# A change to a kernel

A Trainium2 kernel in Tile. Each change is traced through the code before it is run; then its result is given, and at the end why.

## The inputs

From the reference program:

~~~python
D_MODEL = 1024
BATCH = 1
SEQ = 512
DEPTH = 2
MEM_LEN = 256
HEAD_DIM = 64
N_CONV_GROUPS = 6
CONV_CH = N_CONV_GROUPS * HEAD_DIM
CONV_WIDTH = 31
N_Q_HEADS = 6
N_KV_HEADS = 2
SWA_Q = N_Q_HEADS * HEAD_DIM
SWA_KV = N_KV_HEADS * HEAD_DIM
WINDOW = 128
BLOCK = 128
N_MEM_HEADS = 4
MEM_W = N_MEM_HEADS * HEAD_DIM
D_MIX = CONV_CH + SWA_Q + MEM_W
D_IN = 2 * CONV_CH + SWA_Q + 2 * SWA_KV + MEM_W
D_FF = 2816
ROPE_THETA = 10000.0
EPS = 1e-6
kernel_name = "hymba_style_conformer_swa_memory_macaron"
_drawn_inputs = setup_inputs
def setup_inputs(seed: int = 0) -> dict:
    key = jax.random.key(seed)
    ks = iter(jax.random.split(key, 32))
    f32 = jnp.float32
    def w(shape, fan_in):
        return jax.random.normal(next(ks), shape, f32) * (fan_in ** -0.5)
    def gain(shape):
        return 1.0 + 0.02 * jax.random.normal(next(ks), shape, f32)
    def bias(shape):
        return 0.02 * jax.random.normal(next(ks), shape, f32)
    L = DEPTH
    x = jax.random.normal(next(ks), (BATCH, SEQ, D_MODEL), f32)
    mem = jax.random.normal(next(ks), (BATCH, MEM_LEN, D_MODEL), f32)
    positions = jnp.broadcast_to(jnp.arange(SEQ, dtype=jnp.int32)[None, :], (BATCH, SEQ))
    return {
        "x": x,
        "mem": mem,
        "positions": positions,
        "ffn1_norm": gain((L, D_MODEL)),
        "ffn1_w1": w((L, D_MODEL, D_FF), D_MODEL),
        "ffn1_w3": w((L, D_MODEL, D_FF), D_MODEL),
        "ffn1_w2": w((L, D_FF, D_MODEL), D_FF),
        "mix_norm": gain((L, D_MODEL)),
        "w_in": w((L, D_MODEL, D_IN), D_MODEL),
        "conv_w": w((L, CONV_WIDTH, CONV_CH), CONV_WIDTH),
        "conv_b": bias((L, CONV_CH)),
        "conv_ln_g": gain((L, CONV_CH)),
        "conv_ln_b": bias((L, CONV_CH)),
        "swa_q_norm": gain((L, HEAD_DIM)),
        "swa_k_norm": gain((L, HEAD_DIM)),
        "swa_sinks": jax.random.normal(next(ks), (L, N_Q_HEADS), f32),
        "mem_norm": gain((L, D_MODEL)),
        "w_mem_kv": w((L, D_MODEL, 2 * MEM_W), D_MODEL),
        "mem_q_norm": gain((L, HEAD_DIM)),
        "mem_k_norm": gain((L, HEAD_DIM)),
        "w_out": w((L, D_MIX, D_MODEL), D_MIX),
        "ffn2_norm": gain((L, D_MODEL)),
        "ffn2_w1": w((L, D_MODEL, D_FF), D_MODEL),
        "ffn2_w3": w((L, D_MODEL, D_FF), D_MODEL),
        "ffn2_w2": w((L, D_FF, D_MODEL), D_FF),
        "final_norm": gain((L, D_MODEL)),
    }
def setup_inputs(seed=0):
    import zlib
    import numpy as np
    out = dict(_drawn_inputs(seed))
    spreads = {}
    factors = {'ffn1_norm': 4.298,
     'mix_norm': 4.484,
     'conv_ln_g': 4.572,
     'conv_ln_b': 5.1,
     'swa_q_norm': 8.0,
     'swa_k_norm': 8.0,
     'swa_sinks': 27.8,
     'mem_norm': 8.0,
     'mem_q_norm': 8.0,
     'mem_k_norm': 8.0,
     'ffn2_norm': 5.182,
     'conv_b': 2.765}
    for name, (base, spread) in spreads.items():
        noise = np.random.default_rng([zlib.crc32(name.encode()), seed]).standard_normal(out[name].shape)
        drawn = base * np.exp(spread * noise) if base else spread * noise
        out[name] = __import__('jax').numpy.asarray(drawn.astype(out[name].dtype))
    for name, factor in factors.items():
        out[name] = (out[name] * factor).astype(out[name].dtype)
    return out
~~~

## The kernel

This version passes the check below. Lines that stand in the diff are not repeated here, as marked.

~~~python
import math
from contextlib import ExitStack
import numpy as np
import concourse.bass as bass
import concourse.tile as tile
from concourse import mybir
from concourse._compat import with_exitstack
F32 = mybir.dt.float32
F32R = mybir.dt.float32r
I32 = mybir.dt.int32
AF = mybir.ActivationFunctionType
ALU = mybir.AluOpType
AX = mybir.AxisListType
ALL = slice(None)
P = 128
D = 1024
S = 512
L = 2
MEM = 256
KD = D // P
NT = S // P
FF = 2816
NF = FF // P
QUARTERS = ((0, 6), (6, 6), (12, 5), (17, 5))
CC = 3
TAPS = 31
PAD = TAPS - 1
CCH = 384
NH = 6
NM = 4
HD = 64
EPS = 1e-6
NEG = -1e30
HEADS = (0, 3, 1, 4, 2, 5)
N_FFN1, N_MIX, N_FFN2, N_FIN, N_MEM = range(5)
UNIT = 1024
NC_SMALL = CC * TAPS + 3 * CC
# ... lines 38 to 43 stand in the diff
def parts(v):
    a = cut(v, 12)
    b = cut(v - a, 12)
    return a, b, float(np.float32(v - a - b))
@with_exitstack
def trunk(ctx: ExitStack, tc: tile.TileContext, xT, memT, pos, w1a, w3a, w2a, w1b, w3b, w2b,
          wconv, wqk, wvm, wmem, wout, gains, small, rows, consts, out):
    nc = tc.nc
    V, G, A, T = nc.vector, nc.gpsimd, nc.scalar, nc.tensor
    const = ctx.enter_context(tc.tile_pool(name="const", bufs=1))
# ... lines 54 to 60 stand in the diff
    def mm():
# ... lines 62 to 71 stand in the diff
    gn = const.tile([P, L, 5, KD], F32, name="gn")
    G.dma_start(gn, gains)
    cst = const.tile([P, P + 256 + 32], F32, name="cst")
    G.dma_start(cst, consts)
    ident = cst[:, 0:P]
    mask = cst[:, P : P + 256]
    invf = cst[:, P + 256 : P + 288]
    par = const.tile([P, L, NC_SMALL], F32, name="par")
    G.dma_start(par, small)
    rw = const.tile([P, L, ROW], F32, name="rw")
    G.dma_start(rw, rows)
    posi = const.tile([P, NT], I32, name="posi")
    G.dma_start(posi, pos)
    onesq = const.tile([P, P], F32, name="onesq")
    V.memset(onesq, 1.0)
    nhalf = const.tile([P, 8], F32, name="nhalf")
    V.memset(nhalf, -0.5)
    ypad = const.tile([P, CC, PAD + S], F32, name="ypad")
    G.memset(ypad[:, :, 0:PAD], 0.0)
    onec = onesq[:, 0:1]
    nsink = const.tile([P, L, NH], F32, name="nsink")
    V.tensor_scalar(out=nsink, in0=rw[:, :, 4 * HD : 4 * HD + NH], scalar1=-1.0, scalar2=None, op0=ALU.mult)
    def split(hi, lo, x, on):
        A.activation(hi, x, AF.Copy)
        on.tensor_tensor(out=lo, in0=x, in1=hi.bitcast(F32), op=ALU.subtract)
    def split_scaled(hi, lo, x, col):
        A.activation(hi, x, AF.Copy, scale=col)
        V.scalar_tensor_tensor(out=lo, in0=x, scalar=col, in1=hi.bitcast(F32), op0=ALU.mult, op1=ALU.subtract)
    def raw_tile(src, cols):
        raw = wst.tile([P, UNIT], F32, tag="raw", name="raw", bufs=3)
        nc.sync.dma_start(raw[:, 0:cols], src)
        return raw
    def pair():
        return (wst.tile([P, UNIT], F32R, tag="whi", name="whi"), wst.tile([P, UNIT], F32R, tag="wlo", name="wlo"))
    def weights(src, cols, on):
        raw = raw_tile(src, cols)
        hi, lo = pair()
        split(hi[:, 0:cols], lo[:, 0:cols], raw[:, 0:cols], on)
        return hi, lo
    def mm3(ps, a, b, first, last):
        T.matmul(ps, a[0], b[0], start=first, stop=False)
        T.matmul(ps, a[0], b[1], start=False, stop=False)
        T.matmul(ps, a[1], b[0], start=False, stop=last)
    def at(p, *idx):
        return tuple(x[idx] for x in p)
    def blk(k, n=P):
        return slice(k * n, (k + 1) * n)
    def project(ps, w, x):
        for k in range(KD):
            mm3(ps, at(w, ALL, blk(k)), at(x, ALL, k, ALL), k == 0, k == KD - 1)
    def rsq(v, n):
        r = sm(n, f"rsq{n}")
        G.tensor_tensor(out=r, in0=v, in1=nhalf[:, 0:n], op=ALU.pow)
        return r
    def col_sums(acc, n):
        ss = bank([P, 4], "po")
        for t in range(n):
            T.matmul(ss[:, t : t + 1], acc[:, blk(t)], onec, start=True, stop=True)
        return ss
    def rms_cols(acc, n, width):
        ss = col_sums(acc, n)
        v = sm(n, f"ms{n}")
# ... lines 134 to 140 stand in the diff
        T.matmul(pr, onesq, dg.rearrange("p t q -> p (t q)"), start=True, stop=True)
        R = res.tile([P, S], F32, tag=tag, name=tag)
        A.activation(R, pr, AF.Copy)
# ... lines 144 to 158 stand in the diff
        return (res.tile([P, KD, S], F32R, tag="xhi", name="xhi"), res.tile([P, KD, S], F32R, tag="xlo", name="xlo"))
    class Next:
        def __init__(self, gain, *stats):
            self.x, self.gain, self.stats = operand(), gain, stats
        def __call__(self, d):
            split_scaled(self.x[0][:, d, :], self.x[1][:, d, :], h[:, d, :], self.gain[:, d : d + 1])
            for s, scale in self.stats:
                s.add(h[:, d, :], 1.0 if scale is None else scale[:, d : d + 1])
    def ffn(l, w1, w3, w2, x, R, last, aside=None):
        def up(f):
            pp = []
            for w in (w1, w3):
# ... lines 171 to 181 stand in the diff
        g = {}
        for n, (f0, nf) in enumerate(QUARTERS):
            ahead = 1 if n + 1 < len(QUARTERS) else 0
            for f in range(f0, f0 + nf + ahead):
                if f not in g:
                    g[f] = up(f)
            for d in range(KD):
                w = weights(w2[l, d, :, f0 * P : (f0 + nf) * P], nf * P, V)
                ps = mm()
                for j in range(nf):
                    mm3(ps, at(w, ALL, blk(j)), g[f0 + j], j == 0, j == nf - 1)
                V.scalar_tensor_tensor(out=h[:, d, :], in0=ps, scalar=0.5, in1=h[:, d, :], op0=ALU.mult, op1=ALU.add)
                if not ahead:
# ... lines 195 to 202 stand in the diff
        a, a1, a0, k, r, q, z, ang = (x[:, blk(i)].rearrange("p (t e) -> p t e", t=NT) for x in (w1, w2) for i in range(4))
        def rnd(dst, src, mul):
            V.tensor_scalar(out=dst, in0=src, scalar1=mul, scalar2=MAGIC, op0=ALU.mult, op1=ALU.add)
            V.tensor_scalar(out=dst, in0=dst, scalar1=-MAGIC, scalar2=None, op0=ALU.add)
        def mad(dst, x, c, y):
            V.scalar_tensor_tensor(out=dst, in0=x, scalar=c, in1=y, op0=ALU.mult, op1=ALU.add)
        pf = sm(NT, "pf")
        V.tensor_copy(pf, posi)
        V.tensor_tensor(out=ang, in0=invf.unsqueeze(1).to_broadcast(n), in1=pf.unsqueeze(2).to_broadcast(n), op=ALU.mult)
        C = parts(PI2)
        rnd(a, ang, 1.0 / 4096)
        mad(r, a, -4096.0, ang)
        rnd(a1, a, 1.0 / 1024)
        mad(a0, a1, -1024.0, a)
        rnd(k, r, 1.0 / PI2)
        for c in C:
            mad(r, k, -c, r)
        for x, unit in ((a0, 4096.0), (a1, 4096.0 * 1024.0)):
            Q = parts(math.fmod(unit, PI2))
            rnd(k, x, math.fmod(unit, PI2) / PI2)
            V.tensor_scalar(out=q, in0=x, scalar1=Q[0], scalar2=None, op0=ALU.mult)
            mad(q, k, -C[0], q)
            for i in (1, 2):
                V.tensor_scalar(out=z, in0=x, scalar1=Q[i], scalar2=None, op0=ALU.mult)
                mad(z, k, -C[i], z)
                V.tensor_tensor(out=q, in0=q, in1=z, op=ALU.add)
            V.tensor_tensor(out=r, in0=r, in1=q, op=ALU.add)
        def fold(dst, shift):
            V.tensor_scalar(out=dst, in0=r, scalar1=shift, scalar2=None, op0=ALU.add)
            rnd(k, dst, 1.0 / PI2)
            for c in C:
                mad(dst, k, -c, dst)
# ... lines 235 to 244 stand in the diff
    vn = res.tile([P, NT, P], F32, name="vn")
    mz = res.tile([P, 2, 2, MEM], F32, name="mz")
    for i in range(2):
        G.memset(kz[blk(1 - i, HD), i, :], 0.0)
        G.memset(mz[blk(1 - i, HD), :, i, :], 0.0)
    mvn = res.tile([P, 2, 256], F32, name="mvn")
    cv = res.tile([P, CC, S], F32, name="cv")
# ... lines 252 to 270 stand in the diff
            T.transpose(pt[:, c, :], src[:, blk(c)], ident)
# ... lines 272 to 282 stand in the diff
            pp = []
            for i in range(2):
# ... lines 285 to 328 stand in the diff
                             accum_out=den[:, n : n + 1])
            pt = bank([P, 2, 2, P], "pt")
# ... lines 331 to 344 stand in the diff
                T.transpose(pt[:, c, :], z[:, blk(c)], ident)
            for c in range(c1 - c0):
                hi, lo = at(y[CC + c0 + c], ALL, blk(b))
                split(hi, lo, pt[:, c, :], V)
# ... lines 349 to 355 stand in the diff
                T.matmul(ps[:, :, 0:W], qT[:, c, blk(b)], kz[:, :, b0 * P : b0 * P + W], start=True, stop=True)
                for i in range(2):
                    n = 2 * c + i
                    V.tensor_tensor_reduce(out=ps[:, i, 0:W], in0=ps[:, i, 0:W], in1=mask[:, 256 - W : 256], scale=1.0,
                                           scalar=nsink[:, l, n : n + 1], op0=ALU.add, op1=ALU.min, accum_out=nm[:, n : n + 1])
                weighted(c, nk, ps, nm, den, lambda j, i: vn[:, b0 + j, blk(i, HD)], po)
            V.tensor_tensor(out=es, in0=sink, in1=nm, op=ALU.add)
            A.activation(es, es, AF.Exp)
            V.tensor_tensor(out=den, in0=den, in1=es, op=ALU.add)
# ... lines 365 to 371 stand in the diff
                T.matmul(ps, qmT[:, c, blk(b)], mz[:, c], start=True, stop=True)
                V.tensor_reduce(out=nm[:, 2 * c : 2 * c + 2], in_=ps, axis=AX.X, op=ALU.min)
# ... lines 374 to 436 stand in the diff
            ps = (mm, mm, *(lambda t=t: bank([P, S], t) for t in ("sc", "sc", "pt", "pt", "po", "po")))[d]()
            for n in range(5):
                mm3(ps, at(w, ALL, blk(n)), y[CC + n], n == 0, False)
            oo.append(ps)
        for d in range(KD):
            w = weights(wout[l, d, :, 0:CCH], CCH, G)
            for n in range(CC):
                mm3(oo[d], at(w, ALL, blk(n)), y[n], False, n == CC - 1)
            V.tensor_tensor(out=h[:, d, :], in0=oo[d], in1=h[:, d, :], op=ALU.add)
            last(d)
    st = Stat("st")
    nxt = Next(gn[:, 0, N_FFN1], (st, None))
    for d in range(KD):
        nxt(d)
    R = spread(rms_cols(st.acc, NT, D), "R")
    for l in range(L):
        x, st = nxt.x, Stat("st")
        nxt = None
        def into(gain, *stats):
            def last(d):
                nonlocal nxt
                if d == 0:
# ... lines 459 to 474 stand in the diff
        else:
            def last(d):
                st.add(h[:, d, :])
        ffn(l, w1b, w3b, w2b, nxt.x, R, last)
        rf = rms_cols(st.acc, NT, D)
        if st2:
            ss = col_sums(st2.acc, NT)
            v, r2 = sm(NT, "v2"), sm(NT, "r2")
            V.tensor_tensor(out=v, in0=rf, in1=rf, op=ALU.mult)
            V.tensor_tensor(out=v, in0=ss, in1=v, op=ALU.mult)
            V.tensor_scalar(out=v, in0=v, scalar1=1.0 / D, scalar2=EPS, op0=ALU.mult, op1=ALU.add)
            V.tensor_tensor(out=r2, in0=rsq(v, NT), in1=rf, op=ALU.mult)
            R = spread(r2, "R")
        RF = spread(rf, "RL")
        for d in range(KD):
            V.scalar_tensor_tensor(out=h[:, d, :], in0=h[:, d, :], scalar=gn[:, l, N_FIN, d : d + 1], in1=RF,
                                   op0=ALU.mult, op1=ALU.mult)
            if l + 1 == L:
                nc.sync.dma_start(out[:, d, :], h[:, d, :])
def _laid_out(i):
    f = lambda n: np.asarray(i[n])
    cols = lambda a: a.reshape(a.shape[:-1] + (-1, P))
    a = {}
    a["xT"] = f("x").reshape(S, KD, P).transpose(2, 1, 0)
    a["memT"] = f("mem").reshape(MEM, KD, P).transpose(2, 1, 0)
    a["pos"] = f("positions").reshape(NT, P).T
    for s, n in (("a", "ffn1"), ("b", "ffn2")):
        for w in ("1", "3"):
            a["w" + w + s] = f(n + "_w" + w).reshape(L, KD, P, NF, P).transpose(0, 3, 2, 1, 4).reshape(L, NF, P, D)
        a["w2" + s] = f(n + "_w2").reshape(L, NF, P, KD, P).transpose(0, 3, 2, 1, 4).reshape(L, KD, P, FF)
    w = f("w_in")
    o = np.cumsum([0, CCH, CCH, CCH, P, P, 256])
    ua, ug, q, k, v, qm = (w[:, :, o[n] : o[n + 1]] for n in range(6))
    a["wconv"] = np.stack([ua, ug]).reshape(2, L, KD, P, CC, P).transpose(1, 4, 0, 3, 2, 5).reshape(L, CC, 2, P, D)
    q = q.reshape(L, D, NH, HD)[:, :, list(HEADS)].reshape(L, D, CCH)
    def rows2(m):
        n = m.shape[-1]
        return m.reshape(L, 4, 2, P, n).transpose(0, 1, 3, 2, 4).reshape(L, 4, P, 2 * n)
    a["wqk"] = rows2(np.concatenate([q, k], -1))
    a["wvm"] = rows2(np.concatenate([qm, v], -1))
    a["wmem"] = rows2(f("w_mem_kv"))
    wo = f("w_out")
    sw = wo[:, CCH : 2 * CCH].reshape(L, NH, HD, D)[:, list(HEADS)].reshape(L, CCH, D)
    wo = np.concatenate([wo[:, :CCH], sw, wo[:, 2 * CCH :]], 1)
    a["wout"] = wo.reshape(L, KD, P, KD, P).transpose(0, 3, 2, 1, 4).reshape(L, KD, P, D)
    g = np.stack([f(n) for n in ("ffn1_norm", "mix_norm", "ffn2_norm", "final_norm", "mem_norm")], 1)
    a["gains"] = g.reshape(L, 5, KD, P).transpose(3, 0, 1, 2)
    c3 = lambda n: f(n).reshape(L, CC, P).transpose(2, 0, 1)
    cw = f("conv_w").reshape(L, TAPS, CC, P).transpose(3, 0, 2, 1).reshape(P, L, CC * TAPS)
    a["small"] = np.concatenate([cw, c3("conv_b"), c3("conv_ln_g"), c3("conv_ln_b")], -1)
    r = np.concatenate([f("swa_q_norm"), f("swa_k_norm"), f("mem_q_norm"), f("mem_k_norm"), f("swa_sinks")[:, list(HEADS)]], -1)
    a["rows"] = np.broadcast_to(r, (P, L, ROW))
    qi, kj = np.arange(P)[:, None] + P, np.arange(2 * P)[None]
    band = (qi - kj >= 0) & (qi - kj < P)
    invf = (10000.0 ** (-np.arange(0, HD, 2) / HD)).astype(np.float32)
    a["consts"] = np.concatenate([np.eye(P), np.where(band, 0.0, -NEG), np.broadcast_to(invf, (P, 32))], 1).astype(np.float32)
    return {n: np.ascontiguousarray(v) for n, v in a.items()}
def kernel(**inputs):
    import concourse.bacc as bacc
    from concourse.bass_utils import run_bass_kernel_spmd
    nc = bacc.Bacc("TRN2", target_bir_lowering=False, num_devices=1)
    laid = _laid_out(inputs)
    args = {n: nc.dram_tensor(f"in_{n}", a.shape, mybir.dt.from_np(a.dtype), kind="ExternalInput").ap() for n, a in laid.items()}
    out = nc.dram_tensor("out_0", (P, KD, S), F32, kind="ExternalOutput").ap()
    with tile.TileContext(nc, schedule_with_timeline_sim=True) as tc:
        trunk(tc, out=out, **args)
    r = run_bass_kernel_spmd(nc, [{f"in_{n}": a for n, a in laid.items()}], core_ids=[0])
    got = r.results[0]["out_0"]
    return np.ascontiguousarray(got.transpose(2, 1, 0)).reshape(1, S, D)
~~~

## The check

Each version is built for the chip and then run in the instruction-level simulator with its race detector on. The run must end, and the outputs must be finite and agree with the reference within bounds. A version can fail by a data race, a semaphore race, a deadlock, NaN or inf, wrong values, a read of memory that it has not written, or a refusal by the build. The simulator fills memory that was never written with NaN and refuses most reads of bytes that still belong to an earlier tile. Tile gives a tile its slot at its first write; tiles of one tag take their slots in the order in which the code first writes them, while other ready work may be reordered; a deadlock over slots is found when the kernel is built.

## Change 1, to the kernel above

~~~diff
--- before.py
+++ after.py
@@ -38,6 +38,8 @@
 ROW = 4 * HD + NH
 PI2 = 2.0 * math.pi
 MAGIC = 12582912.0
+POOL_TAPS = 0
+ORDER = "c0 q v w0 r0 w1 r1 w2 r2 w3 r3 c1 c2 t0 t1 t2 s"
 def cut(v, bits):
     m, e = math.frexp(v)
     return math.ldexp(math.floor(m * 2**bits), e - bits)
@@ -54,7 +56,7 @@
     res = ctx.enter_context(tc.tile_pool(name="res", bufs=1))
     wst = ctx.enter_context(tc.tile_pool(name="wst", bufs=4))
     gp = ctx.enter_context(tc.tile_pool(name="gp", bufs=8))
-    tmp = ctx.enter_context(tc.tile_pool(name="tmp", bufs=8))
+    tmp = ctx.enter_context(tc.tile_pool(name="tmp", bufs=4))
     sml = ctx.enter_context(tc.tile_pool(name="sml", bufs=4))
     ps_mm = ctx.enter_context(tc.tile_pool(name="ps_mm", bufs=2, space=bass.MemoryType.PSUM))
     ps_ax = ctx.enter_context(tc.tile_pool(name="ps_ax", bufs=2, space=bass.MemoryType.PSUM))
@@ -62,10 +64,10 @@
         return ps_mm.tile([P, S], F32, tag="mm", name="mm")
     def bank(shape, tag):
         return ps_ax.tile(shape, F32, tag=tag, name=tag)
-    def tm(name):
-        return tmp.tile([P, S], F32, tag="t", name=name)
-    def sm(n, tag):
-        return sml.tile([P, n], F32, tag=tag, name=tag)
+    def tm(name, tag="t", bufs=None):
+        return tmp.tile([P, S], F32, tag=tag, name=name, **({"bufs": bufs} if bufs else {}))
+    def sm(n, name, tag="s", bufs=12):
+        return sml.tile([P, 8], F32, tag=tag, name=name, bufs=bufs)[:, 0:n]
     h = res.tile([P, KD, S], F32, name="h")
     for k in range(0, KD, 2):
         A.dma_start(h[:, k : k + 2, :], xT[:, k : k + 2, :])
@@ -134,7 +136,7 @@
         V.tensor_scalar(out=v, in0=ss[:, 0:n], scalar1=1.0 / width, scalar2=EPS, op0=ALU.mult, op1=ALU.add)
         return rsq(v, n)
     def spread(r, tag):
-        dg = tm("dg").rearrange("p (t q) -> p t q", t=NT)
+        dg = tm("dg", "sq", 2).rearrange("p (t q) -> p t q", t=NT)
         V.tensor_tensor(out=dg, in0=ident.unsqueeze(1).to_broadcast([P, NT, P]),
                         in1=r.unsqueeze(2).to_broadcast([P, NT, P]), op=ALU.mult)
         pr = bank([P, S], "sc")
@@ -144,15 +146,13 @@
         return R
     class Stat:
         def __init__(self, tag, n=S):
-            self.acc = res.tile([P, S], F32, tag=tag, name=tag)[:, 0:n]
-            self.first = True
-            self.n = n
+            self.acc, self.tag, self.n = None, tag, n
         def add(self, src, scale=1.0):
-            if self.first:
+            if self.acc is None:
+                self.acc = res.tile([P, S], F32, tag=self.tag, name=self.tag)[:, 0 : self.n]
                 A.activation(self.acc, src, AF.Square, scale=scale)
-                self.first = False
                 return
-            sq = tm("sq")[:, 0 : self.n]
+            sq = tm("sq", "sq", 2)[:, 0 : self.n]
             A.activation(sq, src, AF.Square, scale=scale)
             V.tensor_tensor(out=self.acc, in0=self.acc, in1=sq, op=ALU.add)
     def operand():
@@ -171,11 +171,11 @@
                 ps = mm()
                 project(ps, weights(w[l, f], 1024, V), x)
                 pp.append(ps)
-            u, s, w, g = (tm(n) for n in ("u", "s", "w", "g"))
+            u, g = tm("u", "pr", 3), tm("g")
             V.tensor_tensor(out=u, in0=pp[0], in1=R, op=ALU.mult)
-            A.activation(s, u, AF.Silu)
-            V.tensor_tensor(out=w, in0=pp[1], in1=R, op=ALU.mult)
-            V.tensor_tensor(out=g, in0=s, in1=w, op=ALU.mult)
+            A.activation(u, u, AF.Silu)
+            V.tensor_tensor(out=g, in0=pp[1], in1=R, op=ALU.mult)
+            V.tensor_tensor(out=g, in0=g, in1=u, op=ALU.mult)
             hi, lo = gp.tile([P, S], F32R, tag="ghi", name="ghi"), gp.tile([P, S], F32R, tag="glo", name="glo")
             split(hi, lo, g, V)
             return hi, lo
@@ -195,8 +195,8 @@
                     last(d)
             if aside and not n:
                 aside()
-    cs = const.tile([P, NT, 2, 32], F32, name="cs")
-    sn = const.tile([P, NT, 2, 32], F32, name="sn")
+    cs = const.tile([P, NT, 32], F32, name="cs")
+    sn = const.tile([P, NT, 32], F32, name="sn")
     def rope_tables():
         n = [P, NT, 32]
         w1, w2 = tm("rope1"), tm("rope2")
@@ -235,10 +235,8 @@
             V.tensor_scalar(out=dst, in0=dst, scalar1=3.1415925, scalar2=-3.1415925, op0=ALU.min, op1=ALU.max)
         fold(q, 0.0)
         fold(z, math.pi / 2)
-        A.activation(sn[:, :, 1, :], q, AF.Sin)
-        A.activation(cs[:, :, 0, :], z, AF.Sin)
-        A.activation(cs[:, :, 1, :], z, AF.Sin)
-        V.tensor_scalar(out=sn[:, :, 0, :], in0=sn[:, :, 1, :], scalar1=-1.0, scalar2=None, op0=ALU.mult)
+        A.activation(sn, q, AF.Sin)
+        A.activation(cs, z, AF.Sin)
     qT = res.tile([P, CC, S], F32, name="qT")
     kz = res.tile([P, 2, S], F32, name="kz")
     qmT = res.tile([P, 2, S], F32, name="qmT")
@@ -252,19 +250,29 @@
     rmem = const.tile([P, 2], F32, name="rmem")
     def heads(x):
         return x.rearrange("p (h e) -> p h e", e=HD)
-    def over_heads(row, n):
-        return row.unsqueeze(1).to_broadcast([P, n, HD])
-    def head_norm(src, n, gains_):
-        sq = tm("hsq")[:, 0 : n * HD]
-        A.activation(sq, src, AF.Square)
+    def head_scale(ps, col, n):
+        sq = tm("hsq", "sq", 2)[:, 0 : n * HD]
+        A.activation(sq, ps, AF.Square, scale=col)
         ss, v = sm(n, f"hs{n}"), sm(n, f"hv{n}")
         V.tensor_reduce(out=ss, in_=heads(sq), axis=AX.X, op=ALU.add)
         V.tensor_scalar(out=v, in0=ss, scalar1=1.0 / HD, scalar2=EPS, op0=ALU.mult, op1=ALU.add)
-        r = rsq(v, n)
-        V.tensor_tensor(out=heads(src), in0=heads(src), in1=r.unsqueeze(2).to_broadcast([P, n, HD]), op=ALU.mult)
-        for a, m, row in gains_:
-            x = heads(src[:, a * HD : (a + m) * HD])
-            V.tensor_tensor(out=x, in0=x, in1=over_heads(row, m), op=ALU.mult)
+        return rsq(v, n)
+    def per_head(x, r, n):
+        V.tensor_tensor(out=heads(x), in0=heads(x), in1=r.unsqueeze(2).to_broadcast([P, n, HD]), op=ALU.mult)
+    def row(l, i):
+        return rw[:, l, i * HD : (i + 1) * HD]
+    cg = res.tile([P, NT, 2, 2, 32], F32, name="cg")
+    sg = res.tile([P, NT, 2, 2, 32], F32, name="sg")
+    gmem = const.tile([P, HD], F32, name="gmem")
+    def tables(l):
+        n = [P, NT, 2, 32]
+        for i in range(2):
+            g = row(l, i).rearrange("p (s e) -> p s e", s=2)
+            V.tensor_tensor(out=cg[:, :, i], in0=cs.unsqueeze(2).to_broadcast(n), in1=g.unsqueeze(1).to_broadcast(n), op=ALU.mult)
+            for half, sign in ((0, -1.0), (1, 1.0)):
+                V.scalar_tensor_tensor(out=sg[:, :, i, half], in0=sn, scalar=sign,
+                                       in1=g[:, 1 - half : 2 - half, :].to_broadcast([P, NT, 32]), op0=ALU.mult, op1=ALU.mult)
+        V.tensor_tensor(out=gmem, in0=row(l, 2), in1=row(l, 3), op=ALU.mult)
     def to_columns(dst, src, n):
         pt = bank([P, n, P], "pt")
         for c in range(n):
@@ -272,11 +280,46 @@
         if dst is not None:
             A.activation(dst, pt[:, 0 : dst.shape[1], :], AF.Copy)
         return pt
+    def memory(l):
+        st = Stat("st", MEM) if l == 0 else None
+        pp = [bank([P, S], "po") for _ in range(2)]
+        for i in range(2):
+            raw = raw_tile(memT[:, 4 * i : 4 * i + 4, :], 1024)
+            m = pair()
+            for k in range(4):
+                c = blk(k, MEM)
+                split_scaled(m[0][:, c], m[1][:, c], raw[:, c], gn[:, l, N_MEM, 4 * i + k : 4 * i + k + 1])
+                if st:
+                    st.add(raw[:, c])
+            for n in range(2):
+                w = weights(wmem[l, 2 * i + n], 1024, V)
+                for t in range(2):
+                    for j in range(2):
+                        k = 2 * n + j
+                        mm3(pp[t], at(m, ALL, slice(k * MEM + t * P, k * MEM + t * P + P)), at(w, ALL, blk(j, 512)),
+                            not i and not k, i == 1 and k == 3)
+        if st:
+            V.tensor_copy(rmem, rms_cols(st.acc, 2, D))
+        for t in range(2):
+            A.activation(mvn[:, t, :], pp[t][:, 256:512], AF.Copy, scale=rmem[:, t : t + 1])
+            q = tm("mk")[:, 0:256]
+            A.activation(q, pp[t][:, 0:256], AF.Copy, scale=rmem[:, t : t + 1])
+            r = head_scale(pp[t][:, 0:256], rmem[:, t : t + 1], NM)
+            per_head(q, r, NM)
+            V.tensor_tensor(out=heads(q), in0=heads(q), in1=gmem.unsqueeze(1).to_broadcast([P, NM, HD]), op=ALU.mult)
+            pt = to_columns(None, q, 2)
+            for i in range(2):
+                e = blk(i, HD)
+                A.activation(mz[e, :, i, blk(t)], pt[e], AF.Copy, scale=-(HD**-0.5))
+    def prepare(l):
+        if l == 0:
+            rope_tables()
+        tables(l)
+        memory(l)
     def mixer(l, x, R, rc, last):
         o = CC * TAPS
         conv_w = par[:, l, 0:o].rearrange("p (c j) -> p c j", c=CC)
         conv_b, ln_g, ln_b = (par[:, l, o + i * CC : o + (i + 1) * CC] for i in range(3))
-        gq, gk, gmq, gmk = (rw[:, l, i * HD : (i + 1) * HD] for i in range(4))
         sink = rw[:, l, 4 * HD : 4 * HD + NH]
         y = [(gp.tile([P, S], F32R, tag="ghi", name="yhi"), gp.tile([P, S], F32R, tag="glo", name="ylo")) for _ in range(KD)]
         def conv_in(c):
@@ -285,44 +328,49 @@
                 ps = mm()
                 project(ps, weights(wconv[l, c, i], 1024, G), x)
                 pp.append(ps)
-            u, w, s = (tm(n) for n in ("cu", "cw", "cs"))
+            u, s = ypad[:, c, PAD:], tm("gate", "cv", 2)
             V.tensor_tensor(out=u, in0=pp[0], in1=R, op=ALU.mult)
-            V.tensor_tensor(out=w, in0=pp[1], in1=R, op=ALU.mult)
-            A.activation(s, w, AF.Sigmoid)
-            V.tensor_tensor(out=ypad[:, c, PAD:], in0=u, in1=s, op=ALU.mult)
-        conv_in(0)
-        ww = [weights(wqk[l, i], 1024, G) for i in range(4)]
-        for t in range(NT):
-            ps = mm()
-            for k in range(KD):
-                mm3(ps, at(x, ALL, k, blk(t)), at(ww[k // 2], ALL, blk(k % 2, 512)), k == 0, k == KD - 1)
-            q = tm("q")
-            A.activation(q, ps, AF.Copy, scale=rc[:, t : t + 1])
-            head_norm(q, 8, ((0, NH, gq), (NH, 2, gk)))
-            q2, q3 = tm("q2"), tm("q3")
-            qv, q2v = (z.rearrange("p (h s e) -> p h s e", s=2, e=32) for z in (q, q2))
-            for i in range(2):
-                G.tensor_tensor(out=q2v[:, :, i, :], in0=qv[:, :, 1 - i, :],
-                                in1=sn[:, t, i, :].unsqueeze(1).to_broadcast([P, 8, 32]), op=ALU.mult)
-            V.tensor_tensor(out=heads(q3), in0=heads(q), in1=over_heads(cs[:, t].rearrange("p s e -> p (s e)"), 8), op=ALU.mult)
-            V.tensor_tensor(out=q3, in0=q3, in1=q2, op=ALU.add)
-            pt = to_columns(qT[:, :, blk(t)], q3, 4)
-            for i in range(2):
-                e = blk(i, HD)
-                A.activation(kz[e, i, blk(t)], pt[e, CC, :], AF.Copy, scale=-(HD**-0.5))
-        ww = [weights(wvm[l, i], 768, G) for i in range(4)]
-        for t in range(NT):
-            ps = mm()
-            for k in range(KD):
-                mm3(ps[:, 0:CCH], at(x, ALL, k, blk(t)), at(ww[k // 2], ALL, blk(k % 2, CCH)), k == 0, k == KD - 1)
-            A.activation(vn[:, t, :], ps[:, 256:CCH], AF.Copy, scale=rc[:, t : t + 1])
-            q = tm("mq")[:, 0:256]
-            A.activation(q, ps[:, 0:256], AF.Copy, scale=rc[:, t : t + 1])
-            head_norm(q, NM, ((0, NM, gmq),))
-            to_columns(qmT[:, :, blk(t)], q, 2)
-        yn = [tmp.tile([P, 640], F32, tag="yn", name="yn", bufs=4) for _ in range(NT)]
+            V.tensor_tensor(out=s, in0=pp[1], in1=R, op=ALU.mult)
+            A.activation(s, s, AF.Sigmoid)
+            V.tensor_tensor(out=u, in0=u, in1=s, op=ALU.mult)
+        def queries():
+            ww = [weights(wqk[l, i], 1024, G) for i in range(4)]
+            for t in range(NT):
+                ps = mm()
+                for k in range(KD):
+                    mm3(ps, at(x, ALL, k, blk(t)), at(ww[k // 2], ALL, blk(k % 2, 512)), k == 0, k == KD - 1)
+                q = tm("q")
+                A.activation(q, ps, AF.Copy, scale=rc[:, t : t + 1])
+                r = head_scale(ps, rc[:, t : t + 1], 8)
+                q2 = tm("q2")
+                qv, q2v = (z.rearrange("p (h s e) -> p h s e", s=2, e=32) for z in (q, q2))
+                for i, (h0, n) in enumerate(((0, NH), (NH, 2))):
+                    for half in range(2):
+                        G.tensor_tensor(out=q2v[:, h0 : h0 + n, half, :], in0=qv[:, h0 : h0 + n, 1 - half, :],
+                                        in1=sg[:, t, i, half].unsqueeze(1).to_broadcast([P, n, 32]), op=ALU.mult)
+                for i, (h0, n) in enumerate(((0, NH), (NH, 2))):
+                    z = heads(q)[:, h0 : h0 + n, :]
+                    V.tensor_tensor(out=z, in0=z, in1=cg[:, t, i].rearrange("p s e -> p (s e)").unsqueeze(1).to_broadcast([P, n, HD]),
+                                    op=ALU.mult)
+                V.tensor_tensor(out=q, in0=q, in1=q2, op=ALU.add)
+                per_head(q, r, 8)
+                pt = to_columns(qT[:, :, blk(t)], q, 4)
+                for i in range(2):
+                    e = blk(i, HD)
+                    A.activation(kz[e, i, blk(t)], pt[e, CC, :], AF.Copy, scale=-(HD**-0.5))
+        def values():
+            ww = [weights(wvm[l, i], 768, G) for i in range(4)]
+            for t in range(NT):
+                ps = mm()
+                for k in range(KD):
+                    mm3(ps[:, 0:CCH], at(x, ALL, k, blk(t)), at(ww[k // 2], ALL, blk(k % 2, CCH)), k == 0, k == KD - 1)
+                A.activation(vn[:, t, :], ps[:, 256:CCH], AF.Copy, scale=rc[:, t : t + 1])
+                q = tm("mq")[:, 0:256]
+                A.activation(q, ps[:, 0:256], AF.Copy, scale=rc[:, t : t + 1])
+                per_head(q, head_scale(ps[:, 0:256], rc[:, t : t + 1], NM), NM)
+                to_columns(qmT[:, :, blk(t)], q, 2)
         def weighted(c, nk, scores, nm, den, values, po):
-            pr = tm("pr").rearrange("p (i k) -> p i k", i=2)
+            pr = tm("pr", "pr", 3).rearrange("p (i k) -> p i k", i=2)
             for i in range(2):
                 n = 2 * c + i
                 A.activation(pr[:, i, 0 : nk * P], scores[:, i, 0 : nk * P], AF.Exp, bias=nm[:, n : n + 1], scale=-1.0,
@@ -331,14 +379,14 @@
             for i in range(2):
                 for j in range(nk):
                     T.transpose(pt[:, i, j, :], pr[:, i, blk(j)], ident)
-            ptb = tm("ptb").rearrange("p (i j q) -> p i j q", i=2, j=2)
+            ptb = tm("ptb", "ptb", 2).rearrange("p (i j q) -> p i j q", i=2, j=2)
             A.activation(ptb[:, :, 0:nk, :], pt[:, :, 0:nk, :], AF.Copy)
             for i in range(2):
                 for j in range(nk):
                     T.matmul(po[:, 2 * c + i, :], ptb[:, i, j, :], values(j, i), start=(j == 0), stop=(j == nk - 1))
         def attended(b, c0, c1, po, rd):
             n = 2 * (c1 - c0)
-            z = yn[b][:, c0 * P : c1 * P]
+            z = tmp.tile([P, (c1 - c0) * P], F32, tag=f"yn{c0}", name="yn", bufs=2)
             V.tensor_tensor(out=heads(z), in0=po, in1=rd.unsqueeze(2).to_broadcast([P, n, HD]), op=ALU.mult)
             pt = bank([P, c1 - c0, P], "pt")
             for c in range(c1 - c0):
@@ -349,7 +397,7 @@
         def window(b):
             nk = 2 if b else 1
             b0, W = b - nk + 1, nk * P
-            nm, es, den, rd = (sm(NH, f"a{n}") for n in range(4))
+            nm, es, den, rd = (sm(NH, f"a{n}", "a", 16) for n in range(4))
             po = bank([P, NH, HD], "po")
             for c in range(CC):
                 ps = bank([P, 2, 256], "sc")
@@ -365,7 +413,7 @@
             V.reciprocal(rd, den)
             attended(b, 0, CC, po, rd)
         def recall(b):
-            nm, den, rd = (sm(NM, f"m{n}") for n in range(3))
+            nm, den, rd = (sm(NM, f"m{n}", "a", 16) for n in range(3))
             po = bank([P, NM, HD], "po")
             for c in range(2):
                 ps = bank([P, 2, 256], "sc")
@@ -374,63 +422,43 @@
                 weighted(c, 2, ps, nm, den, lambda j, i: mvn[:, j, blk(2 * c + i, HD)], po)
             V.reciprocal(rd, den)
             attended(b, CC, CC + 2, po, rd)
-        for b in range(NT):
-            window(b)
-        conv_in(1)
-        ms = []
-        st = Stat("st", MEM) if l == 0 else None
-        for i in range(2):
-            raw = raw_tile(memT[:, 4 * i : 4 * i + 4, :], 1024)
-            p = pair()
-            for k in range(4):
-                c = blk(k, MEM)
-                split_scaled(p[0][:, c], p[1][:, c], raw[:, c], gn[:, l, N_MEM, 4 * i + k : 4 * i + k + 1])
-                if st:
-                    st.add(raw[:, c])
-            ms.append(p)
-        if st:
-            V.tensor_copy(rmem, rms_cols(st.acc, 2, D))
-        pp = [mm(), mm()]
-        for i in range(4):
-            w = weights(wmem[l, i], 1024, G)
-            for t in range(2):
-                for j in range(2):
-                    k = 2 * i + j
-                    c = (k % 4) * MEM + t * P
-                    mm3(pp[t], at(ms[k // 4], ALL, slice(c, c + P)), at(w, ALL, blk(j, 512)), k == 0, k == KD - 1)
-        for t in range(2):
-            A.activation(mvn[:, t, :], pp[t][:, 256:512], AF.Copy, scale=rmem[:, t : t + 1])
-            q = tm("mk")[:, 0:256]
-            A.activation(q, pp[t][:, 0:256], AF.Copy, scale=rmem[:, t : t + 1])
-            head_norm(q, NM, ((0, NM, gmk),))
-            pt = to_columns(None, q, 2)
-            for i in range(2):
-                e = blk(i, HD)
-                A.activation(mz[e, :, i, blk(t)], pt[e], AF.Copy, scale=-(HD**-0.5))
-        conv_in(2)
-        for b in range(NT):
-            recall(b)
-        for c in range(CC):
-            V.tensor_scalar(out=cv[:, c, :], in0=ypad[:, c, PAD : PAD + S], scalar1=conv_w[:, c, PAD : PAD + 1],
-                            scalar2=conv_b[:, c : c + 1], op0=ALU.mult, op1=ALU.add)
-            for j in range(PAD):
-                V.scalar_tensor_tensor(out=cv[:, c, :], in0=ypad[:, c, j : j + S], scalar=conv_w[:, c, j : j + 1],
-                                       in1=cv[:, c, :], op0=ALU.mult, op1=ALU.add)
-        s1 = tm("ln1")
-        G.tensor_tensor(out=s1, in0=cv[:, 0, :], in1=cv[:, 1, :], op=ALU.add)
-        G.tensor_tensor(out=s1, in0=s1, in1=cv[:, 2, :], op=ALU.add)
-        pm = bank([P, S], "sc")
-        T.matmul(pm, onesq, s1, start=True, stop=True)
-        st = Stat("st")
-        for c in range(CC):
-            V.scalar_tensor_tensor(out=cv[:, c, :], in0=pm, scalar=-1.0 / CCH, in1=cv[:, c, :], op0=ALU.mult, op1=ALU.add)
-            st.add(cv[:, c, :])
-        RL = spread(rms_cols(st.acc, NT, CCH), "RL")
-        for c in range(CC):
-            z, s = tm("lnz"), tm("lns")
-            V.tensor_tensor(out=z, in0=cv[:, c, :], in1=RL, op=ALU.mult)
-            A.activation(s, z, AF.Silu, scale=ln_g[:, c : c + 1], bias=ln_b[:, c : c + 1])
-            split(y[c][0], y[c][1], s, V)
+        def taps(c):
+            def at_tap(j):
+                return ypad[:, c, j : j + S], conv_w[:, c, j : j + 1]
+            first = TAPS - POOL_TAPS
+            y_, w_ = at_tap(0)
+            V.tensor_scalar(out=cv[:, c, :], in0=y_, scalar1=w_, scalar2=conv_b[:, c : c + 1], op0=ALU.mult, op1=ALU.add)
+            for j in range(1, first):
+                y_, w_ = at_tap(j)
+                V.scalar_tensor_tensor(out=cv[:, c, :], in0=y_, scalar=w_, in1=cv[:, c, :], op0=ALU.mult, op1=ALU.add)
+            if POOL_TAPS:
+                acc = tm("tap", "cv", 2)
+                for j in range(first, TAPS):
+                    y_, w_ = at_tap(j)
+                    z = acc if j == first else tm("tap2", "tap2", 1)
+                    G.tensor_scalar(out=z, in0=y_, scalar1=w_, scalar2=None, op0=ALU.mult)
+                    if j > first:
+                        G.tensor_tensor(out=acc, in0=acc, in1=z, op=ALU.add)
+                V.tensor_tensor(out=cv[:, c, :], in0=cv[:, c, :], in1=acc, op=ALU.add)
+        def swish():
+            s1 = tm("ln1", "cv", 2)
+            G.tensor_tensor(out=s1, in0=cv[:, 0, :], in1=cv[:, 1, :], op=ALU.add)
+            G.tensor_tensor(out=s1, in0=s1, in1=cv[:, 2, :], op=ALU.add)
+            pm = bank([P, S], "sc")
+            T.matmul(pm, onesq, s1, start=True, stop=True)
+            st = Stat("st")
+            for c in range(CC):
+                V.scalar_tensor_tensor(out=cv[:, c, :], in0=pm, scalar=-1.0 / CCH, in1=cv[:, c, :], op0=ALU.mult, op1=ALU.add)
+                st.add(cv[:, c, :])
+            RL = spread(rms_cols(st.acc, NT, CCH), "RL")
+            for c in range(CC):
+                s = tm("swish", "cv", 2)
+                V.tensor_tensor(out=s, in0=cv[:, c, :], in1=RL, op=ALU.mult)
+                A.activation(s, s, AF.Silu, scale=ln_g[:, c : c + 1], bias=ln_b[:, c : c + 1])
+                split(y[c][0], y[c][1], s, V)
+        for step in ORDER.split():
+            f = {"c": conv_in, "q": queries, "v": values, "w": window, "r": recall, "t": taps, "s": swish}[step[0]]
+            f(*map(int, step[1:]))
         oo = []
         for d in range(KD):
             w = weights(wout[l, d, :, CCH:], 640, G)
@@ -459,16 +487,16 @@
                     nxt = Next(gain, *stats)
                 nxt(d)
             return last
-        ffn(l, w1a, w3a, w2a, x, R, into(gn[:, l, N_MIX], (st, None)), None if l else rope_tables)
+        ffn(l, w1a, w3a, w2a, x, R, into(gn[:, l, N_MIX], (st, None)), lambda: prepare(l))
         rc = const.tile([P, NT], F32, tag="rc", name="rc")
         V.tensor_copy(rc, rms_cols(st.acc, NT, D))
         R = spread(rc, "R")
-        st = Stat("st2")
+        st = Stat("st")
         mixer(l, nxt.x, R, rc, into(gn[:, l, N_FFN2], (st, None)))
         R = spread(rms_cols(st.acc, NT, D), "R")
         st, st2 = Stat("st"), None
         if l + 1 < L:
-            st2 = Stat("st2")
+            st2 = Stat("RL")
             gg = const.tile([P, KD], F32, name="gg")
             V.tensor_tensor(out=gg, in0=gn[:, l, N_FIN, :], in1=gn[:, l + 1, N_FFN1, :], op=ALU.mult)
             last = into(gg, (st, None), (st2, gn[:, l, N_FIN]))
~~~

### Trace

1. Hunks in order.
- Constants: `POOL_TAPS = 0`, `ORDER`, a string of 17 steps.
- Pools: `tmp` goes from 8 to 4 buffers. `tm` gains a tag and a count; `sm` now slices `[P, 8]` tiles of tag `"s"` (12) or `"a"` (16).
- `spread`: `dg` moves to tag `"sq"`, 2 buffers.
- `Stat`: `acc` is created at the first `add`; `sq` joins tag `"sq"`.
- `up`: `u` in tag `"pr"` (3), `g` in `"t"`, both worked in place.
- Rope: `cs`, `sn` shrink to `[P, NT, 32]`.
- New `head_scale`, `per_head`, `row`, `cg`, `sg`, `gmem`, `tables`.
- New `memory(l)` with two PSUM tiles of tag `"po"`; `prepare(l)` runs it as the aside of the first feed-forward block.
- Mixer: split into step functions; `u` is written inside `ypad`; `yn` gets tags `yn0`, `yn3`.
- `taps`, `swish` and the dispatch loop over `ORDER`.
- Main loop: the aside runs in both layers; `Stat("st2")` becomes `"st"` or `"RL"`.

2. SBUF space, since `tmp` grew tags.
- Per partition, `tmp`: `t` 8192, `sq` 4096, `pr` 6144, `cv` 4096, `ptb` 4096, `yn0` 3072, `yn3` 2048, together 31744.
- `res`: `h` 16384, `xhi`/`xlo` 32768, `R`/`RL`/`st` 6144, `qT` 6144, `kz` 4096, `qmT` 4096, `vn` 2048, `mz` 4096, `mvn` 2048, `cv` 6144, `cg`/`sg` 4096, together 88064.
- `wst`: 3 × 4096 + 8 × 4096 = 45056. `gp`: 16 × 2048 = 32768. `sml`: 28 × 32 = 896.
- `const`: 320 + 1664 + 816 + 2096 + 16 + 512 + 32 + 6504 + 48 + 1024 + 8 + 256 + 16 + 32 = 13344.
- The sum is 211872. Rounding the small tiles up to 32 bytes adds 128, giving 212000. The Trainium skill's SBUF page gives about 208 KiB usable, 212992 bytes. It fits by roughly 1 KB, so space is tight but not the visible fault.

3. Does the lazy `Stat` let two `"st"` accumulators overlap in the one slot? At layer 0 the initial `st.acc` is summed by `rms_cols` before `ffn` is called. The memory `Stat` would be summed inside the aside. The N_MIX `st` gets its first `add` only in the last quarter, because `last(d)` stands under `if not ahead:`. In the mixer, `swish` finishes its local `st` before `last(d)` runs on the outer one. These lifetimes follow each other.

4. Does `Stat("RL")` collide with a live `RL`? The tile from `swish` has its last read in `V.tensor_tensor(out=s, in0=cv[:, c, :], in1=RL, op=ALU.mult)`, before feed-forward 2. Then `st2.acc` is read by `col_sums(st2.acc, NT)`, and only afterwards does `RF = spread(rf, "RL")` write. No overlap.

5. PSUM tags. `ps_ax` has `bufs=2`, so `"po"` has two slots. Users of `"po"` in the printed lines are `col_sums` (`ss = bank([P, 4], "po")`), window, recall, the output projection and now `memory`. The order inside `memory(0)` needs a run by hand.
- `pp = [bank([P, S], "po") for _ in range(2)]` names two tiles, with no slot yet.
- i = 0, n = 0: t = 0 writes `pp[0]` with start true (`not i and not k`), taking one `"po"` slot. t = 1 writes `pp[1]`, taking the other once earlier `"po"` tiles are released.
- n = 1 (k = 2, 3) and i = 1 (k = 0 to 3) accumulate; the stop comes at i = 1, k = 3.
- Meanwhile `st.add(raw[:, c])` has built the sums of squares, since l = 0 makes `st` a `Stat`.

6. Next comes `V.tensor_copy(rmem, rms_cols(st.acc, 2, D))`. `rms_cols` begins with `ss = col_sums(acc, n)`, which creates a third `"po"` tile. Its first write is `T.matmul(ss[:, t : t + 1], acc[:, blk(t)], onec, ...)`. Could a slot be free there?
- `pp[0]` is released after its last reader. Its readers are `A.activation(mvn[:, t, :], pp[t][:, 256:512], AF.Copy, scale=rmem[:, t : t + 1])`, the copy to `q`, and the Square in `head_scale`. All stand after the `rmem` line, and all take `rmem` as scale.
- `pp[1]` has the same three readers at t = 1.
- `rmem` is written at layer 0 only by the `tensor_copy`, which needs `ss`.

So `ss` waits for `pp[0]` or `pp[1]` to be released; each release waits for activations that read `rmem`; and `rmem` waits for `ss`. The cycle is closed.

7. Can reordering escape it? `ss` could only go first if it took its slot before one of the `pp` tiles. Tiles of one tag are first written in code order, and both `pp` tiles have their first matmul at i = 0, n = 0, ahead of `rms_cols`. `pp[1]` must therefore hold a slot before `ss`. The removed code had `pp = [mm(), mm()]` and computed `rmem` before those matmuls, so `ss` competed with nothing there. The cycle holds on every schedule, and layer 0 always reaches it through `lambda: prepare(l)`.

8. Remaining places, briefly.
- `head_scale` squares the PSUM tile with `scale=col`; ScalarE may read PSUM, and a `[P, 1]` scale is legal.
- RMS scaling is applied after rope in `queries`. The factor is one per row and head, so it commutes with the rotation, and the gains are folded into `cg` and `sg`. Half 0 uses `g[:, 1:2]` with sign -1, which matches the swapped element.
- `gmem` puts the query gain on the memory key; a product per channel is the same either way.
- The GpSimd multiplies read `q`, `sg` and write `q2`, all SBUF.
- `tables` runs after `rope_tables` at layer 0, so `cs` and `sn` are written first. At layer 1 it rewrites `cg` after the last mixer's reads, a dependency that Tile tracks.
- `ypad` in place: `u` is written from `pp[0]`, then multiplied by the gate; the pad columns are untouched.
- `taps` with `POOL_TAPS = 0` gives `first = 31`, taps 0 to 30, and skips the GpSimd branch.
- `sm` slots: at most a few of the 12 are live together; window plus recall use 7 of the 16 per block.

9. Weighing. The `"po"` cycle in `memory(0)` is certain, and it is found when the kernel is built, before any value is computed. SBUF space is the only earlier competitor and adds up to a fit. The forecast is a deadlock over the two `"po"` slots.

Verdict before the run: it deadlocks (chance of passing: 3 in 100).

### Result

The version deadlocked.

~~~text
DeadlockException: Deadlock detected!
Tile po_1069 (needed by I-1070, InstMatmult from kernel.py::131) is waiting for a slot of tag 'po' (without tag= or offset=, a tile's tag is its name) of pool 'ps_ax' (bufs=2); all of that tag's slots are held by po_948, po_949.
Tile mm_1257 (needed by I-1264, InstMatmult from kernel.py::114) is waiting for a slot of tag 'mm' (without tag= or offset=, a tile's tag is its name) of pool 'ps_mm' (bufs=2); all of that tag's slots are held by mm_1144, mm_1216.
Tile whi_1404 (needed by I-1406, InstActivation from kernel.py::97) is waiting for a slot of tag 'whi' (without tag= or offset=, a tile's tag is its name) of pool 'wst' (bufs=4); all of that tag's slots are held by whi_1260, whi_1291, whi_1332, whi_1363.
Tile raw_1505 (needed by I-1506, InstDMACopy from kernel.py::104) is waiting for a slot of tag 'raw' (without tag= or offset=, a tile's tag is its name) of pool 'wst' (bufs=3); all of that tag's slots are held by raw_1402, raw_1433, raw_1474.
If the tiles on a line above must be live at the same time, raise bufs= for their tag or give some of them another tag.
  line 567, in kernel: with tile.TileContext(nc, schedule_with_timeline_sim=True) as tc:
~~~

## Trying a fix

Steps 5 to 7 found this fault: po_948 and po_949 are the two `pp` tiles of `memory(0)`, and po_1069 is `ss`. The `mm`, `whi` and `raw` lines name other tags that filled behind this cycle. The repair moves `pp` to `"sc"`, which nothing in `memory` uses.

~~~diff
--- before.py
+++ after.py
@@ -283,5 +283,5 @@
     def memory(l):
         st = Stat("st", MEM) if l == 0 else None
-        pp = [bank([P, S], "po") for _ in range(2)]
+        pp = [bank([P, S], "sc") for _ in range(2)]
         for i in range(2):
             raw = raw_tile(memT[:, 4 * i : 4 * i + 4, :], 1024)
~~~

With `pp` in both `"sc"` slots, `ss` takes a free `"po"` slot, `rmem` is written and the activations release `pp`. The `spread` calls that also use `"sc"` stand before and after the feed-forward block, and `to_columns` keeps `"pt"`. No PSUM or SBUF space is added. What remains is a fault that the run had not yet reached, such as a value error in the rewritten mixer; none appears in the printed code. Chance of passing: 86 in 100.

The patched version passed the check.

The run confirms that with `pp` in tag `"sc"` the build orders the whole kernel and the simulator accepts its values; the patched version was not run on a chip. The patch cures the fault for the check and keeps the change. It gives up `"sc"` slots for other users while `pp` is live. Reading the `mm`, `whi` and `raw` lines as waits behind the cycle remains an inference. Computing `rmem` before the `pp` matmuls is another place to mend, which was not run.

## Why change 1 failed

The rule that decides the case is that tiles of one tag are first written in code order, as stated under "The check". Before the change `col_sums` used `"po"` as well, but `pp = [mm(), mm()]` used `"mm"`, and `rmem` was computed before its matmuls. One link, not run alone, that likely explains the waits on other tags: `mk` and the feed-forward's `g` share tag `"t"`.

On a chip. The build stops while the instructions are being ordered, so no program exists and nothing reaches a chip.

The trace in hindsight. The forecast was right. Steps 6 and 7 decided it, and the cycle they describe holds.

One phrase of step 7 is false: "`ss` competed with nothing there". In the removed code `window(b)` also used `"po"` before it. Those tiles needed nothing from `rmem`, so they could be released.

The sums of step 2 recount to 211872 and 212000 bytes, within about 208 KiB. The patched version alters no SBUF tile, so its build settles that the space suffices. Its pass also bears out, for the simulator, the rope order, the folded gains and the in-place gate of step 8.

To carry over. When a tile that stays live is moved to another tag, or its first write is moved earlier, list every helper called between its first write and its last use. Check whether one needs a slot of that tag while live tiles hold them all, and whether the uses that would release those tiles depend on that helper's result. Here the scale `rmem` came through `col_sums`.
